# A change to a kernel

A Trainium2 kernel in raw Bass. Each change is traced through the code before it is run; then its result is given, and at the end why.

## The inputs

From the reference program:

~~~python
D_MODEL = 1024
BATCH = 1
SEQ = 512
DEPTH = 2
DEC_BATCH = 1
DEC_SEQ = 32
PAST_LEN = 256
CHUNK = 64
Q_BLOCK = 128
EPS = 1e-6
ROPE_BASE = 10000.0
F32 = jnp.float32
N_AB = DEPTH // 2
N_CD = DEPTH // 2
RET_HEADS = 4
RET_DK = 64
RET_DV = 128
SB_HEADS = 8
SB_DH = 64
BAND_HEADS = 8
BAND_DH = 64
BAND_CHUNKS = 8
BAND_WINDOW = BAND_CHUNKS * CHUNK
REL_CLIP = 128
SSD_HEADS = 8
SSD_P = 64
SSD_GROUPS = 2
SSD_N = 128
SSD_CONV = 4
SSD_INNER = SSD_HEADS * SSD_P
SSD_CONV_DIM = SSD_INNER + 2 * SSD_GROUPS * SSD_N
D_FF = 2816
RET_QK_W = RET_HEADS * RET_DK
RET_V_W = RET_HEADS * RET_DV
SB_W = SB_HEADS * SB_DH
BAND_W = BAND_HEADS * BAND_DH
AB_IN = 2 * RET_QK_W + 2 * RET_V_W + 3 * SB_W
AB_OUT = RET_V_W + SB_W
CD_IN = 3 * BAND_W + SSD_INNER + SSD_CONV_DIM + SSD_HEADS
CD_OUT = BAND_W + SSD_INNER
kernel_name = 'hybrid_streaming_encoder_step'
~~~

The reference program's inputs, by name, type and shape:

~~~text
x_prompt: float32 [1, 512, 1024]
x_sample: float32 [1, 32, 1024]
state_ret: float32 [1, 1, 4, 64, 128]
cache_sb_k: float32 [1, 1, 256, 8, 64]
cache_sb_v: float32 [1, 1, 256, 8, 64]
cache_band_k: float32 [1, 1, 256, 8, 64]
cache_band_v: float32 [1, 1, 256, 8, 64]
state_ssm: float32 [1, 1, 8, 64, 128]
state_conv: float32 [1, 1, 3, 1024]
norm_g: float32 [2, 3, 1024]
ffn_w_in: float32 [2, 2, 1024, 5632]
ffn_w_out: float32 [2, 2, 2816, 1024]
final_g: float32 [1024]
w_in_ab: float32 [1, 1024, 3072]
ret_gain: float32 [1, 512]
w_out_ab: float32 [1, 1024, 1024]
w_in_cd: float32 [1, 1024, 3080]
rel_bias: float32 [1, 8, 257]
conv_w: float32 [1, 4, 1024]
conv_b: float32 [1, 1024]
dt_bias: float32 [1, 8]
a_log: float32 [1, 8]
d_skip: float32 [1, 8]
ssd_gain: float32 [1, 512]
w_out_cd: float32 [1, 1024, 1024]
~~~

## The kernel

This version passes the check below. Parts that the changes do not touch are left out, as marked.

~~~python
from contextlib import ExitStack
import numpy as np
import concourse.bass as bass
from concourse import mybir
ALU = mybir.AluOpType
ACT = mybir.ActivationFunctionType
AXX = mybir.AxisListType.X
F32 = mybir.dt.float32
F32R = mybir.dt.float32r
P = 128
LP, LS = 512, 32
T = LP + LS
# ... lines 13 to 26 left out
TILES = LP // P
NORMS = 7
OFF = {0: 0, 1: 512, 3: 896, 2: 1024}
LEN = {j: LP - P * j for j in range(TILES)}
ZW = 1280
# ... lines 32 to 39 left out
def tables():
    c = np.zeros((P, NCONST), np.float64)
    r = np.arange(P)
    row, col = r[:, None], r[None, :]
# ... lines 44 to 50 left out
    same = row // 64 == col // 64
# ... lines 52 to 55 left out
    for h in range(RET_H):
# ... lines 57 to 59 left out
        half = slice(64 * (h % 2), 64 * (h % 2) + 64)
        at = C_QDEC + LS * (h // 2)
# ... lines 62 to 73 left out
def trunk(nc, ins, outs, ret_cdec):
    with ExitStack() as ctx:
        at = [(nc.sbuf_base + 63) // 64 * 64]
# ... lines 77 to 107 left out
        SC = DC * 0 + 2 * T * 4
        sq_t = place("sq_t", [4, T], F32, free_at)
        sk_t = place("sk_t", [4, T], F32, free_at + 8704)
        sv_n = place("sv_n", [5, 512], F32, free_at + 17408)
# ... lines 112 to 120 left out
        att = place("att", [ZW], F32, ssum_at)
# ... lines 122 to 124 left out
        ro = place("ro", [4, T], F32, a_at)
        rsq = place("rsq", [4, T], F32, a_at + 8704)
        se = [place("se0", [ZW], F32, tab_at + 8192), place("se1", [ZW], F32, tab_at),
              place("se2", [ZW], F32, u_at), place("se3", [ZW], F32, u_at + 23552)]
        sps = [place("sps0", [2, ZW], F32R, a_at + 4 * SC + 17408), place("sps1", [2, ZW], F32R, u_at + 5120)]
        cr = place("cr", [4, P], F32R, tg_at)
        CR_NEGT, CR_NEG1, CR_ID, CR_MASK = range(4)
        bq_t = place("bq_t", [4, T], F32, free_at)
        bk_t = place("bk_t", [4, T], F32, free_at + 8704)
        bv_n = place("bv_n", [5, 512], F32, free_at + 17408)
        bc_t = place("bc_t", [4, T], F32, a_at + 2 * SC)
        dtn = place("dtn", [5, 40], F32, free_at + 27648)
        cs = place("cs", [DC, 3], F32, a_at + 4 * SC + 28480)
        cnew = place("cnew", [DC, 2, 3], F32, a_at + 4 * SC + 28576)
        cd_end = free_at + 28448
        zs = place("zs", [4, T], F32, a_at + 4 * SC)
        xs_n = place("xs_n", [5, 512], F32, a_at + 4 * SC + 8704)
        b_n = place("b_n", [5, 256], F32, a_at + 4 * SC + 18944)
        xpad = place("xpad", [2, 550], F32, a_at + 4 * SC + 24064)
        cacc = place("cacc", [547], F32, a_at)
        dtda = place("dtda", [T], F32, a_at + SC)
        dtl = place("dtl", [T], F32, a_at + SC + 2176)
        dtr = place("dtr", [T], F32, sil_at)
        hl = place("hl", [SSD_H, P], F32, ssum_at)
        cbm = place("cbm", [SSD_G, P], F32, ssum_at + 4096)
        eg = place("eg", [2, 24], F32, ssum_at + 5120)
        ea = place("ea", [1], F32, ssum_at + 6400)
        seg = place("seg", [SSD_H, P], F32, tg_at)
        xd = place("xd", [512], F32, a_at)
        xw = place("xw", [512], F32, a_at + 2048)
        yn = place("yn", [512], F32, a_at + 4096)
        yt = place("yt", [512], F32, a_at + 6144)
        sst = place("sst", [2, 512], F32, a_at + 4 * SC + 24064)
        yq = place("yq", [4, T], F32, a_at + 4 * SC + 8704)
        yout = place("yout", [DC, T], F32, a_at)
        bqz = place("bqz", [4, 2, LS], F32, sil_at)
        bst = place("bst", [2, 3, 2], F32, sil_at + 1024)
        pr = [place("pr0", [2, 512], F32, ssum_at), place("pr1", [2, 512], F32, a_at + 36352)]
        pt = place("pt", [2, 512], F32, tg_at)
        bsm = place("bsm", [2, PAST + LS], F32, u_at)
        kb_t = place("kb_t", [4, PAST], F32, u_at + 10240)
        vb_n = place("vb_n", [2, 512], F32, u_at + 14336)
        assert max(ab_end, cd_end) <= nc.sbuf_usable_end, (ab_end, cd_end, nc.sbuf_usable_end)
        ps = ctx.enter_context(nc.psum_tensor("ps", [P, 8, 512], F32))
        psf = ps[:].rearrange("p b n -> p (b n)")
        def bank(b, lo=0, hi=512, r0=0, r1=P):
            return ps[r0:r1, b, lo:hi]
        def pair(b):
            return ps[:, b:b + 2, 0:HT]
        def halves(ap):
            return ap.rearrange("p (a b) -> p a b", a=2)
        def sem(name):
            return ctx.enter_context(nc.semaphore(name))
        def C(at_, n=P, r0=0, r1=P):
            return const[r0:r1, at_:at_ + n]
        x_loaded = [sem(f"x_loaded{m}") for m in range(DC)]
        par_loaded, const_loaded, tab_loaded = sem("par_loaded"), sem("const_loaded"), sem("tab_loaded")
        cache_loaded, bt_loaded, cdc_loaded = sem("cache_loaded"), sem("bt_loaded"), sem("cdc_loaded")
        raw_loaded = [sem("raw_loaded0"), sem("raw_loaded1")]
        w_high = sem("w_high")
        w_split = [sem("w_split0"), sem("w_split1")]
        prod_done = [sem("prod_done0"), sem("prod_done1")]
        evac = [sem("evac0"), sem("evac1")]
        u_high, u_ready = sem("u_high"), sem("u_ready")
        first_loaded, ones_ready, ss_part = sem("first_loaded"), sem("ones_ready"), sem("ss_part")
        sq_done, ss_added, ss_total, rms_root, rstd_ready = (
            sem("sq_done"), sem("ss_added"), sem("ss_total"), sem("rms_root"), sem("rstd_ready"))
        sil_done, glu_done, act_high, act_ready = (
            sem("sil_done"), sem("glu_done"), sem("act_high"), sem("act_ready"))
        out_done = sem("out_done")
        y_ready = sem("y_ready")
        dve_step, act_step, pool_step = sem("dve_step"), sem("act_step"), sem("pool_step")
        conv_src, tp_done, tp_free = sem("conv_src"), sem("tp_done"), sem("tp_free")
        rot_src, rot_done, rot_free, rg_ready = sem("rot_src"), sem("rot_done"), sem("rot_free"), sem("rg_ready")
        rs_done, rs_att, ro_done, ro_evac, ro_sq, ro_ss, ro_root, ret_mix, cr_ready = (
            sem("rs_done"), sem("rs_att"), sem("ro_done"), sem("ro_evac"), sem("ro_sq"), sem("ro_ss"),
            sem("ro_root"), sem("ret_mix"), sem("cr_ready"))
        kt_done, kd_ready, st_done, st_ready = sem("kt_done"), sem("kd_ready"), sem("st_done"), sem("st_ready")
        qs_ready, skv_out = sem("qs_ready"), [sem("skv_out0"), sem("skv_out1")]
        rqk_ready, half_done, half_free = sem("rqk_ready"), sem("half_done"), sem("half_free")
# ... lines 205 to 210 stand in the diff
        z_silu = sem("z_silu")
        g_done, g_exp, cb_done, hl_ready, seg_done, seg_exp, m_ready, xw_ready, y_done, y_sum, yt_done, yz_done = (
            sem("g_done"), sem("g_exp"), sem("cb_done"), sem("hl_ready"), sem("seg_done"), sem("seg_exp"),
            sem("m_ready"), sem("xw_ready"), sem("y_done"), sem("y_sum"), sem("yt_done"), sem("yz_done"))
        s_scaled, sst_ready, sst_loaded, yss_done, y_root, ssd_mix = (
            sem("s_scaled"), sem("sst_ready"), sem("sst_loaded"), sem("yss_done"), sem("y_root"), sem("ssd_mix"))
        bq_ready = sem("bq_ready")
        bs_done, b_max, b_exp, b_norm, bp_done, bp_copied, bo_done, band_mix, bt_masked = (
            sem("bs_done"), sem("b_max"), sem("b_exp"), sem("b_norm"), sem("bp_done"), sem("bp_copied"),
            sem("bo_done"), sem("band_mix"), sem("bt_masked"))
        y_sq, conv_left = sem("y_sq"), sem("conv_left")
        stages = []
        for f in range(2):
            stages += [(ins["wf_in"][f, 0], GC, DC), (ins["wf_out"][f, 0], DC // 2, GC),
                       (ins["wf_in"][f, 1], GC, DC), (ins["wf_out"][f, 1], DC // 2, GC)]
            if f == 0:
                stages += [(ins["w_ab"], 12, DC), (ins["w_abo"][0], DC // 2, DC // 2),
                           (ins["w_abo"][1], DC // 2, DC // 2)]
        for f in range(2, 4):
            stages += [(ins["wf_in"][f, 0], GC, DC), (ins["wf_out"][f, 0], DC // 2, GC),
                       (ins["wf_in"][f, 1], GC, DC), (ins["wf_out"][f, 1], DC // 2, GC)]
            if f == 2:
                stages += [(ins["w_bv"], 2, DC), (ins["w_dt"], 1, DC), (ins["w_cd"], 10, DC),
                           (ins["w_cdo"][0], DC // 2, DC // 2), (ins["w_cdo"][1], DC // 2, DC // 2)]
        STAGE = {}
        pairs, slot = 0, [0, 0]
        for n, (arr, count, K) in enumerate(stages):
            lone = arr is ins["w_dt"]
            STAGE[n] = (pairs, slot[0], slot[1], count, K, lone)
            pairs += count
            slot = [slot[0] + count, slot[1] + (0 if lone else count)]
        FFN_STAGE = [0, 7, 11, 20]
        AB_IN, AB_RET, AB_OUT, CD_V, CD_DT, CD_IN, CD_SSD, CD_OUT = 4, 5, 6, 15, 16, 17, 18, 19
        BAND = [(c, t) for c in range(3) for t in range(TILES)] + [(3, TILES)] + [(3, t) for t in range(TILES)]
        BAND_N = len(BAND)
        IN_AT = {0: 20, 1: 21, 2: 22, 3: 23}
        SECOND_AT = [6, 10, 15]
        FIRST_OUT = [p_ - 4 + sum(q < p_ for q in SECOND_AT) for p_ in range(BAND_N)]
# ... lines 249 to 254 stand in the diff
            if count >= 2:
                with eng.Fori(0, count // 2) as i:
                    for j in range(2):
                        body(2 * i + j, (first + j) % 2, i, j)
            if count % 2:
                body(count - 1, (first + count - 1) % 2, count // 2, 0)
        ctx.enter_context(nc.allow_non_contiguous_dma(reason="small tables"))
        block = ctx.enter_context(nc.Block())
        @block.sync
        def _(sp):
            for n, (arr, count, K) in enumerate(stages):
                first, c0, c1, _, _, lone = STAGE[n]
                width = (1 if lone else 2) * K * P
                def load(i, par_, *_):
                    sp.dma_start(wraw[:, par_, 0:width], arr[i]).then_inc(raw_loaded[par_], 16)
                def load_after(i, par_, *_):
                    sp.wait_ge(w_split[1], c1 + i - 1)
                    load(i, par_)
                if n == 0:
                    sp.dma_start(wraw[:, 0, 0:K * P], arr[0][:, 0:K * P]).then_inc(first_loaded, 16)
                    for m in range(1, DC, 2):
                        sp.dma_start(x[:, m, :], ins["x"][m]).then_inc(x_loaded[m], 16)
                    sp.dma_start(wraw[:, 0, K * P:2 * K * P], arr[0][:, K * P:2 * K * P]).then_inc(raw_loaded[0], 16)
                    sp.wait_ge(x_loaded[DC - 1], 16)
                    load(1, 1)
                    with sp.Fori(1, count // 2) as it:
                        for j in range(2):
                            load_after(2 * it + j, j)
                    load_after(count - 1, (count - 1) % 2)
                elif n == CD_IN:
                    for i in range(count):
                        if i == 1:
                            sp.wait_ge(w_split[0], c0)
                        sp.wait_ge(w_split[1], c1 + max(i - 1, 0))
                        load(i, (first + i) % 2)
                else:
                    pairs_loop(sp, n, load_after)
        @block.gpsimd
        def _(pool):
            high = ctx.enter_context(pool.register("highs"))
            pool.reg_mov(high, 0)
            for n, (arr, count, K) in enumerate(stages):
                first, c0, c1, _, _, lone = STAGE[n]
                per = 1 if lone else 2
                def split(i, par_, it, j):
                    start = n == 0 and isinstance(i, int) and i == 0
                    if not start:
                        pool.wait_ge(raw_loaded[par_], 16 * ((first + j) // 2 + 1 + it))
                    for s in range(per):
                        if start:
                            pool.wait_ge((first_loaded, raw_loaded[0])[s], 16)
                        if not isinstance(i, int) or (c0, c1)[s] + i:
                            pool.wait_ge(prod_done[s], (c0, c1)[s] + i)
                        pool.reg_add(high, high, 1)
                        raw = wraw[:, par_, s * K * P:(s + 1) * K * P]
                        nc.gpsimd.tensor_scalar(wh[:, s, 0:K * P], raw, 1.0, 1.0, ALU.mult,
                                                ALU.mult).then_inc(w_high, 1)
                        pool.wait_ge(w_high, pool.snap(high))
                        nc.gpsimd.tensor_tensor(wl[:, s, 0:K * P], raw, wh[:, s, 0:K * P].bitcast(F32),
                                                ALU.subtract).then_inc(w_split[s], 1)
                if n == 0:
                    split(0, 0, 0, 0)
                    split(1, 1, 0, 1)
                    with pool.Fori(1, count // 2) as it:
                        for j in range(2):
                            split(2 * it + j, j, it, j)
                    split(count - 1, (count - 1) % 2, count // 2, 0)
                else:
                    pairs_loop(pool, n, split)
        @block.tensor
        def _(pe):
            def product(s, c, K, act_t, ready, base, k0=0, mixes=None, b0=0):
                pe.wait_ge(w_split[s], c + 1)
                if not isinstance(c, int) or c:
                    pe.wait_ge(evac[s], c)
                for k in range(K):
                    if ready is not None:
                        pe.wait_ge(ready, mixes[k] if mixes else base + k + 1)
                    for w, parts in ((wh, (0, 1)), (wl, (0,))):
                        for part in parts:
# ... lines 335 to 340 left out
            def half_product(s, c, K, act_t, half, b):
                if half == 0:
                    pe.wait_ge(w_split[s], c + 1)
                for k in range(K):
                    for w, parts in ((wh, (0, 1)), (wl, (0,))):
                        for part in parts:
# ... lines 347 to 360 left out
            def run(stage, act_t, ready, base, lo=0, hi=None, body=None):
                _, c0, c1, count, K, _ = STAGE[stage]
                hi = count if hi is None else hi
                if hi - lo == 1:
                    product(0, c0 + lo, K, act_t, ready, base)
                    product(1, c1 + lo, K, act_t, ready, base)
# ... lines 367 to 369 left out
                with pe.Fori(lo, hi) as i:
                    product(0, c0 + i, K, act_t, ready, base)
                    product(1, c1 + i, K, act_t, ready, base)
                    if body:
                        body(i - lo)
# ... lines 375 to 379 left out
            def opening():
# ... lines 381 to 383 left out
                for k in range(K):
                    pe.wait_ge(u_ready, k + 1)
                    for w, parts in ((wh, (0, 1)), (wl, (0,))):
                        for part in parts:
# ... lines 388 to 468 left out
            def ret_scores(h):
# ... lines 470 to 473 left out
                else:
                    pe.wait_ge(rs_att, RET_SEQ[h - 1])
                pe.wait_ge(rqk_ready, 3 + c)
                for j in (0, 1, 3, 2):
                    last = nc.tensor.matmul(psf[:, OFF[j]:OFF[j] + LEN[j]],
                                            rqk[b:b + 64, 2 + c, j * P:(j + 1) * P], rqk[b:b + 64, c, j * P:LP],
                                            start=(j != 3), stop=True, skip_group_check=True)
                last.then_inc(rs_done, 1)
            def ret_scores_sample():
                pe.wait_ge(kd_ready, 4)
                pe.wait_ge(qs_ready, 1)
                for h in range(RET_H):
                    last = nc.tensor.matmul(bank(5, h * LS, (h + 1) * LS, 0, LS), rqk[:, 2 + h // 2, LP:T],
                                            qz[:, h // 2, h % 2, :], start=True, stop=True, skip_group_check=True)
                last.then_inc(rs_done, 1)
            def ret_out(h):
                pe.wait_ge(rs_att, RET_SEQ[h])
                if h == 0:
                    pe.wait_ge(evac[1], c1 + 7)
                else:
                    pe.wait_ge(ro_evac, RET_SEQ[h - 1])
                for j in range(TILES):
                    last = nc.tensor.matmul(bank(3, j * P, 512), rv_n[:, j, h * P:(h + 1) * P],
                                            att[:, OFF[j]:OFF[j] + LEN[j]], start=(j == 0), stop=(j == TILES - 1))
                last.then_inc(ro_done, 1)
            def ret_out_sample():
                pe.wait_ge(rs_att, 2)
                pe.wait_ge(cache_loaded, 16)
                pe.wait_ge(qs_ready, 1)
                for h in range(RET_H):
                    o = bank(5, P + h * LS, P + (h + 1) * LS)
                    nc.tensor.matmul(o, rv_n[0:LS, 4, h * P:(h + 1) * P], att_s[0:LS, h, :],
                                     start=True, stop=False, skip_group_check=True)
                    last = nc.tensor.matmul(o, s0[:, h // 2, :], qs[:, h // 2, h % 2, :],
                                            start=False, stop=True, skip_group_check=True)
                last.then_inc(ro_done, 1)
            def ret_sums(h):
                pe.wait_ge(ro_sq, RET_SEQ[h])
                if h == 0:
                    pe.wait_ge(kd_ready, 4)
                else:
                    pe.wait_ge(ro_root, h + 1)
                nc.tensor.matmul(bank(4), C(C_ONE), rsq[:, h, 0:LP], start=True, stop=True).then_inc(ro_ss, 1)
            def ret_sums_sample():
                pe.wait_ge(ro_sq, 2)
                nc.tensor.matmul(bank(5, 0, P), C(C_ONE), rsq[:, :, LP:T], start=True, stop=True).then_inc(ro_ss, 1)
            def ret_state():
                pe.wait_ge(ro_root, 1)
                for c in range(2):
                    for j in range(TILES):
                        for h in (2 * c, 2 * c + 1):
                            b = 64 * (h % 2)
                            nc.tensor.matmul(bank(5, c * P, (c + 1) * P, b, b + 64), kd[:, j, h * 64:(h + 1) * 64],
                                             rv_n[:, j, h * P:(h + 1) * P], start=(j == 0), stop=(j == TILES - 1),
                                             skip_group_check=True)
                for h in range(RET_H):
                    c, b = h // 2, 64 * (h % 2)
                    last = nc.tensor.matmul(bank(5, 256 + c * P, 256 + (c + 1) * P, b, b + 64),
                                            kd[0:LS, 4, h * 64:(h + 1) * 64],
                                            rv_n[0:LS, 4, h * P:(h + 1) * P], start=True, stop=True,
                                            skip_group_check=True)
                last.then_inc(st_done, 1)
            def stick_z(p_):
                h = HEADS[p_]
                B = 512 * 3 * (p_ % 2)
                if p_ == 0:
                    pe.wait_ge(rs_att, 5)
                    pe.wait_ge(evac[0], c0 + 11)
                    pe.wait_ge(cr_ready, 4)
                elif p_ == 1:
                    pe.wait_ge(ro_evac, 5)
                    pe.wait_ge(ro_root, 5)
                    pe.wait_ge(st_ready, 2)
                else:
                    pe.wait_ge(sb_w, p_ - 1)
                if p_ == 2:
                    pe.wait_ge(evac[1], c1 + 11)
                if p_ == 4:
                    pe.wait_ge(cache_loaded, 48)
                    pe.wait_ge(qs_ready, 2)
# ... lines 554 to 567 stand in the diff
                            at_ = B + 256 * kt + 2 * LS * c
                            nc.tensor.matmul(psf[:, at_:at_ + 2 * LS], kc_t[:, c, kt * P:(kt + 1) * P],
                                             sqz[:, c, :, :], start=(c == 0 and kt == 0), stop=False,
                                             skip_group_check=True)
                        at_ = B + 512 + 2 * LS * c
                        nc.tensor.matmul(psf[0:LS, at_:at_ + 2 * LS], sk_t[:, c, LP:T],
                                         sqz[:, c, :, :], start=(c == 0), stop=False,
                                         skip_group_check=True)
                    for hh in range(SB_H):
                        at_ = B + 512 + LS * hh
                        last = nc.tensor.matmul(psf[0:LS, at_:at_ + LS], C(C_ID, LS, 0, LS),
                                                C(C_MASKNEG, LS, 0, LS), start=False, stop=False,
                                                skip_group_check=True)
                last.then_inc(z_done, 1)
            def stick_cum(p_):
                h = HEADS[p_]
# ... lines 584 to 600 stand in the diff
                        n = P if kt < 2 else LS
                        o = psf[0:n, B + 256 * kt:B + 256 * (kt + 1)]
                        last = nc.tensor.matmul(o, C(C_NEGT, n, 0, n), S[0:n, 256 * kt:256 * (kt + 1)], start=False,
                                                stop=(kt == 2), skip_group_check=True)
                        for k2 in range(kt + 1, 3):
                            n2 = P if k2 < 2 else LS
                            nc.tensor.matmul(o, C(C_NEG1, n, 0, n2), S[0:n2, 256 * k2:256 * (k2 + 1)],
                                             start=False, stop=(k2 == 2), skip_group_check=True)
                last.then_inc(cum_done, 1)
            def stick_out(p_, before):
                two = (p_ - 1, p_)
                pe.wait_ge(sb_w, p_ + 1)
                if before:
# ... lines 614 to 627 stand in the diff
                pe.wait_ge(sb_w, p_ + 1)
                pe.wait_ge(so_mix, before)
                for c in range(4):
                    for kt in range(3):
                        n = P if kt < 2 else LS
                        for hh in (2 * c, 2 * c + 1):
                            b = 64 * (hh % 2)
                            v = vc_n[:, kt, hh * 64:(hh + 1) * 64] if kt < 2 else sv_n[0:LS, 4, hh * 64:(hh + 1) * 64]
                            at_ = 256 * kt + LS * hh
                            last = nc.tensor.matmul(bank(6, c * LS, (c + 1) * LS, b, b + 64), v,
                                                    W[0:n, at_:at_ + LS], start=(kt == 0), stop=(kt == 2),
                                                    skip_group_check=True)
                last.then_inc(so_done, 1)
            _, r0, r1, _, KR, _ = STAGE[AB_RET]
            def ret_product(j):
                m, half = j // 2, j % 2
                s, c = m % 2, (r0, r1)[m % 2] + m // 2
                if half:
                    pe.wait_ge(half_free, len(chunks) + m + 1)
                elif m == 0:
                    pe.wait_ge(half_free, len(chunks))
                    pe.wait_ge(ret_mix, 4)
                else:
                    q = m - 1
                    pe.wait_ge(evac[q % 2], (r0, r1)[q % 2] + q // 2 + 1)
                half_product(s, c, KR, a, half, 7)
            keys_turn(0)
            part_a(0)
            ret_scores(0)
            part_b(0)
            keys_turn(1)
            part_a(1)
            ret_out(0)
            ret_scores_sample()
            part_b(1)
            ret_scores(1)
            part_a(2)
            ret_out_sample()
            part_b(2)
            ret_out(1)
            part_a(3)
            ret_scores(2)
            ret_sums_sample()
            part_b(3)
            ret_sums(0)
            ret_state()
            part_a(4)
            ret_out(2)
            part_b(4)
            ret_scores(3)
            ret_sums(1)
            part_a(5)
            ret_out(3)
            part_b(5)
            ret_sums(2)
            part_a(6)
            ret_sums(3)
            part_b(6)
            part_a(7)
            stick_z(0)
            part_b(7)
            stick_z(1)
            part_a(8)
            part_b(8)
            stick_cum(0)
            part_a(9)
            part_b(9)
            stick_z(2)
            ret_product(0)
            ret_product(1)
            stick_cum(1)
            for p_ in range(2, LAST):
                stick_z(p_ + 1)
                ret_product(2 * p_ - 2)
                stick_cum(p_)
                ret_product(2 * p_ - 1)
                if p_ == 2:
                    stick_out(1, 0)
                elif p_ == 4:
                    stick_out(3, 1)
# ... lines 708 to 760 left out
            def ssd_sums(t):
                n = P if t < TILES else LS
                r = slice(t * P, t * P + n)
# ... lines 764 to 767 left out
                nc.tensor.matmul(bank(1, 0, 8, 0, n), C(C_LE, n, 0, n), da, start=True, stop=True,
                                 skip_group_check=True)
                nc.tensor.matmul(bank(1, 8, 16, 0, n), C(C_GT, n, 0, n), da, start=True, stop=True,
                                 skip_group_check=True)
                nc.tensor.matmul(bank(1, 16, 24), C(C_ONE, P, 0, n), da, start=True, stop=True,
                                 skip_group_check=True)
                for g in range(SSD_G):
                    last = nc.tensor.matmul(bank(1, 256 + g * P, 256 + g * P + n, 0, n), bc_t[:, g, r],
                                            bc_t[:, 2 + g, r], start=True, stop=True, skip_group_check=True)
                last.then_inc(cb_done, 1)
                pe.wait_ge(hl_ready, t + 1)
                for h in range(SSD_H):
                    last = nc.tensor.matmul(bank(2 + h // 4, (h % 4) * P, (h % 4) * P + n, 0, n),
                                            hl[0:n, h, 0:n], C(C_LE, n, 0, n), start=True, stop=True,
                                            skip_group_check=True)
                last.then_inc(seg_done, 1)
            def ssd_states(t):
                n = P if t < TILES else LS
                r = slice(t * P, t * P + n)
# ... lines 787 to 792 left out
                S = sst[:, 0 if t < TILES else 1, :]
                for g in range(SSD_G):
                    nc.tensor.matmul(bank(4, g * 256, (g + 1) * 256, 0, n), bc_t[:, 2 + g, r],
                                     S[:, g * 256:(g + 1) * 256], start=True, stop=True, skip_group_check=True)
                pe.wait_ge(xw_ready, t + 1)
                for g in range(SSD_G):
                    last = nc.tensor.matmul(bank(6, g * 256, (g + 1) * 256), b_n[0:n, t, g * P:(g + 1) * P],
                                            xw[0:n, g * 256:(g + 1) * 256], start=True, stop=True,
                                            skip_group_check=True)
                last.then_inc(s_scaled, 1)
            def ssd_out(t):
                n = P if t < TILES else LS
                pe.wait_ge(m_ready, t + 1)
                for h in range(SSD_H):
                    last = nc.tensor.matmul(bank(5, h * 64, (h + 1) * 64, 0, n), seg[0:n, h, 0:n],
                                            xd[0:n, h * 64:(h + 1) * 64], start=True, stop=True,
                                            skip_group_check=True)
# ... lines 810 to 826 left out
            def band_s(n):
                c, t = BAND[n]
                B = 2 + 2 * (n % 2)
# ... lines 830 to 835 left out
                if t < TILES:
                    w = (t + 1) * P
                    for e in range(2):
                        r = slice(64 * e, 64 * e + 64)
                        last = nc.tensor.matmul(bank(B + e, 0, w), bq_t[r, c, t * P:(t + 1) * P], bk_t[r, c, 0:w],
                                                start=True, stop=True)
                else:
                    pe.wait_ge(cdc_loaded, 64)
                    pe.wait_ge(bq_ready, 1)
                    for g in range(2):
                        for i in range(2):
                            nc.tensor.matmul(bank(B + g, 0, PAST, 64 * i, 64 * i + 64), bqz[:, 2 * g + i, :, :],
                                             kb_t[:, 2 * g + i, :], start=True, stop=True, skip_group_check=True)
                        for i in range(2):
                            last = nc.tensor.matmul(bank(B + g, PAST, PAST + LS, 64 * i, 64 * i + 64),
                                                    bqz[:, 2 * g + i, :, :], bk_t[:, 2 * g + i, LP:T],
                                                    start=True, stop=True, skip_group_check=True)
# ... lines 853 to 872 left out
            def band_out(n):
# ... lines 874 to 878 left out
                if t < TILES:
                    for j in range(t + 1):
                        for e in range(2):
                            h, b = 2 * c + e, 64 * e
                            last = nc.tensor.matmul(bank(1, t * P, (t + 1) * P, b, b + 64),
                                                    bv_n[:, j, h * 64:(h + 1) * 64], pt[:, e, j * P:(j + 1) * P],
                                                    start=(j == 0), stop=(j == t), skip_group_check=True)
                else:
                    for cc in range(4):
                        for j in range(3):
                            m = P if j < 2 else LS
                            for e in range(2):
                                h, b = 2 * cc + e, 64 * e
                                v = vb_n[:, j, h * 64:(h + 1) * 64] if j < 2 else bv_n[0:LS, 4, h * 64:(h + 1) * 64]
                                at_ = j * P + LS * (h % 4)
                                last = nc.tensor.matmul(bank(1, cc * LS, (cc + 1) * LS, b, b + 64), v,
                                                        pt[0:m, h // 4, at_:at_ + LS], start=(j == 0), stop=(j == 2),
                                                        skip_group_check=True)
# ... lines 897 to 953 left out
        def _(act):
# ... lines 955 to 989 left out
            def take_turned(dst, lo):
                act.wait_ge(tp_done, turned[0] + 1)
                nc.scalar.copy(dst[:, 0:TILES, lo:lo + P], bank(6).rearrange("p (t c) -> p t c", t=TILES))
                nc.scalar.copy(dst[0:LS, 4, lo:lo + P], bank(7, 0, P, 0, LS)).then_inc(tp_free, 1)
# ... lines 994 to 1004 left out
            for c in range(4):
                act.wait_ge(evac[c % 2], STAGE[AB_IN][1 + c % 2] + 2 + c // 2 + 1)
                act.dma_start(outs["sv"][c], tg[:, c % 2, :]).then_inc(skv_out[c % 2], 16)
                take_turned(sv_n, c * P)
# ... lines 1009 to 1037 left out
            def stick_parts(h):
                return [(slice(0, P), slice(0, ZW))] if h < SB_H else [
                    (slice(0, P), slice(0, 512)), (slice(0, LS), slice(512, 768))]
            def stick_ln(p_):
# ... lines 1042 to 1050 left out
                B = 512 * 3 * (p_ % 2)
                S = se[p_ % 4]
                for r, cc in stick_parts(HEADS[p_]):
                    last = nc.scalar.activation(S[r, cc], psf[r, B + cc.start:B + cc.stop], ACT.Abs)
                link(last)
                for r, cc in stick_parts(HEADS[p_]):
                    e = S[r, cc]
                    last = nc.scalar.activation(e, e, ACT.Exp, scale=-1.0)
                link(last)
                for r, cc in stick_parts(HEADS[p_]):
                    e = S[r, cc]
                    last = nc.scalar.activation(e, e, ACT.Ln, bias=par[r, P_EPS + 1:P_EPS + 2])
                last.then_inc(sb_ln, 1)
            def stick_w(p_):
                act.wait_ge(cum_done, p_ + 1)
                act.wait_ge(sb_sp, p_ + 1)
                B = 512 * 3 * (p_ % 2)
                S = se[p_ % 4]
                for r, cc in stick_parts(HEADS[p_]):
                    last = nc.scalar.activation(S[r, cc], psf[r, B + cc.start:B + cc.stop], ACT.Exp)
                last.then_inc(sb_w, 1)
            stick_ln(0)
            for p_ in range(LAST + 1):
# ... lines 1074 to 1080 left out
                if p_ == 4:
                    for c in range(4):
                        act.dma_start(outs["sk"][c], sk_t[:, c, :]).then_inc(out_done, 16)
# ... lines 1084 to 1196 left out
        def _(dve):
# ... lines 1198 to 1249 left out
            def ffn(f, n):
                inv_rms(n)
                for g in range(G):
# ... lines 1253 to 1255 left out
                    with dve.Fori(0, GC) as i:
# ... lines 1257 to 1262 left out
                        hi = a[:, bass.ds(i, 1), 0, :].rearrange("p a t -> p (a t)")
                        lo = a[:, bass.ds(i, 1), 1, :].rearrange("p a t -> p (a t)")
                        split(hi, lo, tg[:, 1, :], act_high, done + i + 1, act_ready)
# ... lines 1266 to 1305 left out
            def part(n, half):
                s, p_ = chunks[n]
                cols_ = slice(half * HT, (half + 1) * HT)
# ... lines 1309 to 1311 left out
                elif p_ < 10:
                    dst, factor = sq_t[:, 2 * (p_ - 8) + s, cols_], DH ** -0.5
                else:
                    dst, factor = sk_t[:, 2 * (p_ - 10) + s, cols_], 1.0
# ... lines 1316 to 1321 left out
            def ret_keys(c):
                dve.wait_ge(kt_done, c + 1)
                kdec = C(C_KDEC, 16).rearrange("p (t h) -> p t h", h=4)[:, :, 2 * c:2 * c + 2]
                V.tensor_tensor(kd[:, 0:TILES, c * P:(c + 1) * P].rearrange("p t (h d) -> p t h d", h=2),
                                bank(4).rearrange("p (t h d) -> p t h d", t=TILES, h=2),
                                kdec.unsqueeze(3).broadcast_to([P, TILES, 2, 64]), ALU.mult).then_inc(kd_ready, 1)
                ks = const[0:LS, C_KDEC + 16 + 2 * c:C_KDEC + 18 + 2 * c]
                V.tensor_tensor(kd[0:LS, 4, c * P:(c + 1) * P].rearrange("p (h d) -> p h d", h=2),
                                bank(5, 0, P, 0, LS).rearrange("p (h d) -> p h d", h=2),
                                ks.unsqueeze(2).broadcast_to([LS, 2, 64]), ALU.mult).then_inc(kd_ready, 1)
            RET_SEQ = [1, 3, 4, 5]
            def ret_att(h):
# ... lines 1334 to 1336 left out
                for j in range(TILES):
                    last = V.tensor_tensor(att[:, OFF[j]:OFF[j] + LEN[j]], psf[:, OFF[j]:OFF[j] + LEN[j]],
                                           tab[:, A_DEC + LP * h:A_DEC + LP * h + LEN[j]], ALU.mult)
# ... lines 1340 to 1373 left out
            def stick_parts(h):
                return [(slice(0, P), slice(0, ZW))] if h < SB_H else [
                    (slice(0, P), slice(0, 512)), (slice(0, LS), slice(512, 768))]
            def stick_log(p_):
                h = HEADS[p_]
                dve.wait_ge(sb_ln, p_ + 1)
                B = 512 * 3 * (p_ % 2)
                S = se[p_ % 4]
                for r, cc in stick_parts(h):
                    last = V.scalar_tensor_tensor(S[r, cc], psf[r, B + cc.start:B + cc.stop], 0.0, S[r, cc],
# ... lines 1384 to 1389 left out
            def stick_split(p_):
                if HEADS[p_] == SB_H:
                    return
                S = se[p_ % 4]
# ... lines 1394 to 1396 left out
                V.tensor_scalar(sps[p_ % 2][:, 0, :], S[:, :], 1.0, None, ALU.mult).then_inc(sb_high, 1)
                dve.wait_ge(sb_high, high[0])
                V.tensor_tensor(sps[p_ % 2][:, 1, :], S[:, :], sps[p_ % 2][:, 0, :].bitcast(F32),
# ... lines 1400 to 1413 left out
            def ret_add(j):
                m, half = j // 2, j % 2
                s = m % 2
                cols_ = slice(half * HT, (half + 1) * HT)
# ... lines 1418 to 1427 left out
            for i in range(2):
                r = slice(64 * i, 64 * i + 64)
# ... lines 1430 to 1452 left out
            for to, at_ in ((CR_NEGT, C_NEGT), (CR_NEG1, C_NEG1), (CR_ID, C_ID), (CR_MASK, C_MASKNEG)):
                V.tensor_scalar(cr[:, to, :], C(at_), 1.0, None, ALU.mult).then_inc(cr_ready, 1)
# ... lines 1455 to 1464 left out
            for i in range(2):
                r = slice(64 * i, 64 * i + 64)
                last = V.tensor_copy(sqz[r, :, i, :], sq_t[r, :, LP:T])
# ... lines 1468 to 1555 left out
            def part_evac(n):
                m, half = n // 2, n % 2
                s, p_ = chunks[m]
                cols_ = slice(half * HT, (half + 1) * HT)
# ... lines 1560 to 1567 left out
            def heads(ap, n, width=64):
                return ap.unsqueeze(2).broadcast_to([n, SSD_H, width])
            def head_rows(ap, n=P):
                return ap[0:n, :].rearrange("p (h d) -> p h d", h=SSD_H)
            def ssd_gates(t):
# ... lines 1573 to 1575 left out
                V.tensor_tensor(hl[0:n, :, 0:n], C(C_GT, n, 0, n).unsqueeze(1).broadcast_to([n, SSD_H, n]),
                                heads(dtn[0:n, t, 32:40], n, n), ALU.mult).then_inc(hl_ready, 1)
            def ssd_inputs(t):
# ... lines 1579 to 1587 left out
                link(V.tensor_tensor(cbm[0:n, :, 0:n], bank(1, 256, 512, 0, n).rearrange(
                    "p (g c) -> p g c", g=2)[:, :, 0:n], C(C_LE, n, 0, n).unsqueeze(1).broadcast_to(
                    [n, SSD_G, n]), ALU.mult))
                V.tensor_tensor(head_rows(yt, n), X3, heads(par[0:n, P_DSKIP:P_DSKIP + 8], n), ALU.mult)
            def ssd_matrix(t):
                n = P if t < TILES else LS
                dve.wait_ge(seg_exp, t + 1)
                for g in range(SSD_G):
                    sg = seg[0:n, 4 * g:4 * g + 4, 0:n]
                    last = V.tensor_tensor(sg, sg, cbm[0:n, g:g + 1, 0:n].broadcast_to([n, 4, n]), ALU.mult)
                last.then_inc(m_ready, 1)
            def ssd_sum(t):
                n = P if t < TILES else LS
                S = sst[:, 0 if t < TILES else 1, :]
# ... lines 1602 to 1609 left out
                V.tensor_tensor(head_rows(S), head_rows(S), heads(eg[:, t % 2, 16:24], P),
                                ALU.mult).then_inc(sst_ready, 1)
                dve.wait_ge(sst_ready, 2 * t + 1)
                V.tensor_tensor(S, bank(6), S, ALU.add).then_inc(sst_ready, 1)
# ... lines 1614 to 1664 left out
            def ssd_add(j):
                m, half = j // 2, j % 2
                s = m % 2
                cols_ = slice(half * HT, (half + 1) * HT)
# ... lines 1669 to 1674 left out
            def band_max(n):
                c, t = BAND[n]
                B = 2 + 2 * (n % 2)
# ... lines 1678 to 1683 left out
                for e in range(2):
                    bias = bt[:, 2 * c + e, (3 - t) * P:512] if t < TILES else bsm[:, e, :]
                    V.tensor_tensor_reduce(pr[n % 2][:, e, 0:w], bank(B + e, 0, w), bias, -1.0, 3e38,
# ... lines 1687 to 1697 left out
            def band_mix_(n):
                c, t = BAND[n]
                dve.wait_ge(bo_done, n + 1)
                if t < TILES:
                    src, hi, lo = bank(1), a[:, 4 + c, 0, 0:LP], a[:, 4 + c, 1, 0:LP]
                else:
                    src = bank(1, 0, P).rearrange("p (c q) -> p c q", c=4)
                    hi, lo = a[:, 4:8, 0, LP:T], a[:, 4:8, 1, LP:T]
                link(V.tensor_scalar(hi, src, 1.0, None, ALU.mult))
                V.tensor_tensor(lo, src, hi.bitcast(F32), ALU.subtract).then_inc(band_mix, 1)
# ... lines 1708 to 1713 left out
            for n in range(BAND_N):
# ... lines 1715 to 1726 left out
                if n == 4:
                    for i in range(2):
                        r = slice(64 * i, 64 * i + 64)
# ... lines 1730 to 1742 left out
def kernel(x_prompt, x_sample, state_ret, cache_sb_k, cache_sb_v, cache_band_k, cache_band_v,
# ... lines 1744 to 1815 left out
    def part(k, lo, hi):
        return np.ascontiguousarray(rows[k][lo:hi]).reshape(1, 1, hi - lo, 8, 64)
# ... lines 1818 to 1828 left out
~~~

## The check

Each version is built for the chip and then run in the instruction-level simulator with its race detector on. The run must end, and the outputs must be finite and agree with the reference within bounds. A version can fail by a data race, a semaphore race, a deadlock, NaN or inf, wrong values, a read of memory that it has not written, or a refusal by the build. The simulator fills memory that was never written with NaN and refuses most reads of bytes that still belong to an earlier tile.

## Change 1, to the kernel above

~~~diff
--- before.py
+++ after.py
@@ -205,6 +205,7 @@
         z_done, sb_ln, sb_sp, sb_high, cum_done, sb_w, so_done, so_mix = (
             sem("z_done"), sem("sb_ln"), sem("sb_sp"), sem("sb_high"), sem("cum_done"), sem("sb_w"),
             sem("so_done"), sem("so_mix"))
+        z_fifth = sem("z_fifth")
         conv_acc, conv_out, dt_evac, dt_ln, dt_ready, dtn_done, dtn_ready, a_neg = (
             sem("conv_acc"), sem("conv_out"), sem("dt_evac"), sem("dt_ln"), sem("dt_ready"), sem("dtn_done"),
             sem("dtn_ready"), sem("a_neg"))
@@ -249,6 +250,9 @@
         CD_CHUNKS = 12
         HALVES_AB, HALVES_CD = 10 + DC, 10 + DC + CD_CHUNKS
         HEADS = list(range(4)) + [SB_H] + list(range(4, SB_H))
+        UNIT = [[(3, 3), (3, 2), (3, 1), (3, 0), (0, 0)], [(2, 2), (2, 1), (2, 0), (1, 1), (1, 0)]]
+        def block_at(e, i):
+            return 512 * e + P * i if i < 4 else 1024 + P * e
         LAST = SB_H
         def pairs_loop(eng, n, body):
             first, _, _, count, _, _ = STAGE[n]
@@ -554,14 +558,25 @@
                     pe.wait_ge(evac[0], c0 + 12)
                     pe.wait_ge(evac[1], c1 + 12)
                 if h < SB_H:
-                    c, b = h // 2, 64 * (h % 2)
-                    for j in (0, 1, 3, 2):
-                        nc.tensor.matmul(psf[:, B + OFF[j]:B + OFF[j] + LEN[j]],
-                                         sk_t[b:b + 64, c, j * P:(j + 1) * P], sq_t[b:b + 64, c, j * P:LP],
-                                         start=(j != 3), stop=False, skip_group_check=True)
-                    for j in range(TILES):
-                        last = nc.tensor.matmul(psf[:, B + OFF[j]:B + OFF[j] + P], cr[:, CR_ID, :],
-                                                cr[:, CR_MASK, :], start=False, stop=False, skip_group_check=True)
+                    c, unit = h // 2, UNIT[h % 2]
+                    for n in range(5):
+                        for e, i in ((0, (n + 4) % 5), (1, n)):
+                            t, j = unit[i]
+                            r, o = slice(64 * e, 64 * e + 64), B + block_at(e, i)
+                            if (e, i) == (1, 4):
+                                pe.wait_ge(z_fifth, h + 1)
+                            last = nc.tensor.matmul(psf[:, o:o + P], sk_t[r, c, j * P:(j + 1) * P],
+                                                    sq_t[r, c, t * P:(t + 1) * P],
+                                                    start=(i == 0 or (i == 4 and e == 0)), stop=False,
+                                                    skip_group_check=True)
+                            if (e, i) == (0, 4):
+                                last.then_inc(z_fifth, 1)
+                    for e in range(2):
+                        for i, (t, j) in enumerate(unit):
+                            if t == j:
+                                o = B + block_at(e, i)
+                                last = nc.tensor.matmul(psf[:, o:o + P], cr[:, CR_ID, :], cr[:, CR_MASK, :],
+                                                        start=False, stop=False, skip_group_check=True)
                 else:
                     for c in range(4):
                         for kt in range(2):
@@ -584,17 +599,26 @@
                 B = 512 * 3 * (p_ % 2)
                 pe.wait_ge(sb_sp, p_ + 1)
                 if h < SB_H:
-                    for j in range(TILES):
-                        o = B + OFF[j]
-                        for part in range(2):
-                            S = sps[p_ % 2][:, part, :]
-                            last = nc.tensor.matmul(psf[:, o:o + LEN[j]], cr[:, CR_NEGT, :],
-                                                    S[:, OFF[j]:OFF[j] + LEN[j]], start=False,
-                                                    stop=(part == 1 and j == TILES - 1), skip_group_check=True)
-                            for jj in range(j + 1, TILES):
-                                last = nc.tensor.matmul(psf[:, o + P * (jj - j):o + LEN[j]], cr[:, CR_NEG1, :],
-                                                        S[:, OFF[jj]:OFF[jj] + LEN[jj]], start=False,
-                                                        stop=(part == 1 and jj == TILES - 1), skip_group_check=True)
+                    parts = [sps[p_ % 2][:, part, :] for part in range(2)]
+                    for lo, hi in ((0, 512), (512, 1024), (1024, ZW)):
+                        for S in parts:
+                            nc.tensor.matmul(psf[:, B + lo:B + hi], cr[:, CR_NEGT, :], S[:, lo:hi], start=False,
+                                             stop=False, skip_group_check=True)
+                    end = (4, 3)[h % 2]
+                    for n in range(1, end):
+                        for e in range(2):
+                            lo = 512 * e + P * (n - 1)
+                            for S in parts:
+                                o = psf[:, B + lo + P:B + 512 * e + P * end]
+                                last = nc.tensor.matmul(o.rearrange("p (n c) -> p n c", c=P), cr[:, CR_NEG1, :],
+                                                        S[:, lo:lo + P].unsqueeze(1).broadcast_to([P, end - n, P]),
+                                                        start=False, stop=(n == end - 1), skip_group_check=True)
+                    if h % 2:
+                        for S in parts:
+                            diag = S[:, 0:1024].rearrange("p (e c) -> p e c", e=2)[:, :, 3 * P:4 * P]
+                            last = nc.tensor.matmul(psf[:, B + 1024:B + ZW].rearrange("p (e c) -> p e c", e=2),
+                                                    cr[:, CR_NEG1, :], diag, start=False, stop=True,
+                                                    skip_group_check=True)
                 else:
                     S = se[p_ % 4]
                     for kt in range(3):
@@ -614,14 +638,14 @@
                     pe.wait_ge(so_mix, before)
                 else:
                     pe.wait_ge(evac[1], c1 + 12)
-                for j in range(TILES):
-                    for q in two:
-                        h = HEADS[q]
-                        b = 64 * (h % 2)
-                        last = nc.tensor.matmul(bank(6, j * P, 512, b, b + 64),
-                                                sv_n[:, j, h * 64:(h + 1) * 64],
-                                                se[q % 4][:, OFF[j]:OFF[j] + LEN[j]],
-                                                start=(j == 0), stop=(j == TILES - 1))
+                c = HEADS[p_] // 2
+                for q in two:
+                    for i, (t, j) in enumerate(UNIT[HEADS[q] % 2]):
+                        for e in range(2):
+                            h, b, at_ = 2 * c + e, 64 * e, block_at(e, i)
+                            last = nc.tensor.matmul(bank(6, t * P, (t + 1) * P, b, b + 64),
+                                                    sv_n[:, j, h * 64:(h + 1) * 64], se[q % 4][:, at_:at_ + P],
+                                                    start=(t == j), stop=(j == 0), skip_group_check=True)
                 last.then_inc(so_done, 1)
             def stick_out_sample(p_, before):
                 W = se[p_ % 4]
~~~

### Trace

1. The hunks in order.
- Semaphore `z_fifth` is added.
- `UNIT` and `block_at` are added. They give ten 128-column blocks, five for each of the heads e=0 and e=1 of a pair.
- `stick_z` now fills the three banks at B=0 or 1536 with one unit of both heads. It gains a wait and an increment of `z_fifth`.
- `stick_cum` now follows the new layout, with a broadcast moving operand and a strided one.
- `stick_out` reads `se[q % 4]` by blocks and writes bank 6 with new start/stop flags.

2. Coverage. `UNIT[0]` holds (3,3),(3,2),(3,1),(3,0),(0,0). `UNIT[1]` holds (2,2),(2,1),(2,0),(1,1),(1,0). Together these are all ten pairs with t>=j. `block_at` gives 0,128,256,384,1024 for e=0 and 512,640,768,896,1152 for e=1. That makes ten disjoint blocks filling exactly 0..1280 = `ZW`. The unchanged ACT and DVE passes take `slice(0, ZW)` whole, so they read only written columns. Both names are defined before the engine functions that use them.

3. `stick_z` order by hand.
- n=0: (e0,i4) to B+1024, then (e1,i0) to B+512.
- n=1: (e0,i0) to B, (e1,i1) to B+640.
- n=2: (e0,i1), (e1,i2).
- n=3: (e0,i2), (e1,i3).
- n=4: (e0,i3) to B+384, (e1,i4) to B+1152.

Every block comes once. Key block j is stationary and query block t is moving, so the rows are keys and the columns queries, as in the removed lines.

4. Do two row tiles meet in one bank? e=0 uses partitions 0:64 and e=1 uses 64:128. The Trainium skill's PSUM page says TensorE writes from different row tiles into one bank and quadrant collide. Banks B/512 and B/512+1 each see only one row tile. Bank B/512+2 sees both: (e0,i4) and (e1,i4). Between them stands `pe.wait_ge(z_fifth, h + 1)`, met by the increment attached to the (e0,i4) matmul itself, which fires on completion. The mask matmuls that follow span all 128 rows. The removed code also issued 64-row scores and then full-row masks in the same banks. That pair is not the measured case of two row tiles of one tiling mode, and MATMULs complete in program order.

5. `z_fifth` values. `HEADS` is 0,1,2,3,8,4,5,6,7. Only h<8 increments. After h=0 the value is 1, and after h=3 it is 4. The sample head adds nothing. h=4 waits for 5, and h=7 waits for 8. Each wait needs exactly its own call's increment, issued four trips earlier on the same queue. One producer and ordered counts leave no ambiguous wait and no cycle.

6. Do start flags destroy anything? `start=(i == 0 or (i == 4 and e == 0))`. Bank B gets its start at (e0,i0), and i1..i3 find clear bits and overwrite. Bank B+512 does the same from (e1,i0). Bank B+1024 starts at (e0,i4). (e1,i4) finds its columns clear and overwrites them, leaving e0's columns alone. Each start is the first write to its bank in the call.

7. Masks. For `t == j`, unit 0 gives i=0 and i=4, and unit 1 gives i=0 (2,2) and i=3 (1,1). These are both heads' diagonals, all in columns whose bits are set, so the mask adds. No diagonal is missed.

8. Old contents and source readiness. The waits at the head of `stick_z` are kept: `rs_att` 5 for banks 0-2, `ro_evac`/`ro_root`/`st_ready` for 3-5, then `sb_w` >= p_-1. For p_=2 that is `sb_w` 1, meaning head position 0's last read of banks 0-2 is done. Does a unit read another chunk of q or k? `c = h // 2` is the same chunk as before, only both partition halves of it. h=0 needs k chunk 0 (`evac[0]`, c0+11), and h=2 needs chunk 1 (`evac[1]`, c1+11). The `+ 12` waits for later chunks are kept. The line bearing the condition over those is `if p_ == 4:`.

9. `stick_cum`, even h, `end`=4. Three NEGT matmuls of 512, 512 and 256 columns each stay in one bank and cover every block's own triangle. n=1 takes block 0 (key 3) into blocks 1..3. n=2 takes block 1 (key 2) into 2..3. n=3 takes block 2 (key 1) into 3. Block i therefore gets all later keys of query 3. Block (0,0) needs none.

10. Odd h, `end`=3. n=1 takes (2,2) into (2,1),(2,0). n=2 takes (2,1) into (2,0). The output stops at B+512e+384, so (1,1) is not touched. The last pair takes `[:, :, 3 * P:4 * P]`, source columns 384 and 896, which are (1,1) of e0 and e1. It goes into 1024 and 1152, which are (1,0) of each. The e order matches.

11. Operand legality. The moving operand `[P, end - n, P]` has middle step 0 and at most 384 columns. The output is the same shape and contiguous in one bank. The strided source is [P,2,128] with step 512 along the free dimension. Dim 0 carries the partitions in both. `cr` and `sps` are both F32R. The Trainium skill sets no bar on a repeated read in a moving operand, and nothing printed refuses it. Some uncertainty about the builder remains here.

12. Is `last` the final matmul? Even h: `last` is n=3, e=1, second part, the last one issued. Odd h: it is the second `diag` matmul. Completion in program order makes `cum_done` cover everything. In even units bank B+1024 never gets stop=True. The PSUM page states that `last_mm` has no observable effect, and `stick_ln` already reads these banks mid-group under `skip_group_check=True`. A `stop` before the second part in a bank is equally without effect on the bits.

13. `stick_out`. `c = HEADS[p_] // 2`: p_=1 gives 0, p_=3 gives 1, p_=6 gives 2, p_=8 gives 3. `two` holds the even head's position, then the odd one's: (5,6) means heads 4 and 5. So `UNIT` index 0 goes with the first slot and 1 with the second, matching what was written. The sample at position 4 is never in a pair.

14. Does a start in bank 6 wipe an open sum? For one half: (3,3) starts, (3,2),(3,1),(3,0) add, then (0,0) starts. t=3 is finished by then, and only bits are cleared. Next (2,2) starts, two adds follow, (1,1) starts, and (1,0) adds. Groups in one half never overlap. The other head's groups sit in other quadrants, since b is 0 or 64, and the zero region covers only the quadrants written. All four t ranges get written in both halves.

15. Lifetimes. `stick_out` still waits for `sb_w` >= p_+1, and so for both slots. It reads the same `se` slots and `sv_n` heads as before. The `before` and evac waits are unchanged, and `so_done` hangs on the last matmul.

16. Weighing. The riskiest new access is e=1's fifth score block in the bank that e=0's row tile wrote, and `pe.wait_ge(z_fifth, h + 1)` closes it. Next comes the broadcast moving operand, whose shapes and types agree. The sums equal the former ones block by block. No fault is found, so the forecast is that this version should pass.

Verdict before the run: it passes the check (chance of passing: 87 in 100).

### Result

The version passed the check. It also gave the right result on a Trainium2 chip.

## Why change 1 passed

A near version failed with a data race:

~~~text
PsumBankConflict: PSUM bank conflict (core 0): PE WRITE(ps) and the earlier PE WRITE(ps) both use PSUM bank 2, partitions 0-31, and nothing orders them: the earlier instruction is PE instruction #4346 and engine PE is only synchronized with PE instructions through #4321. PSUM collision: two Tensor Engine matmuls from different row tiles (stationary operands at SBUF partitions 0 and 64, tiling mode 64x128) write the same PSUM bank quadrant (partitions 0-127 and 0-127) without ordering. The PE array runs different row tiles of one tiling mode concurrently; on trn2 this is NRT error 1004 (PSUM_COLLISION) at 4 or more fp32 columns per matmul and silently wrong sums at 1-2 columns.
[cut]
~~~

From that version to this one:

~~~diff
--- before.py
+++ after.py
@@ -206,4 +206,5 @@
             sem("z_done"), sem("sb_ln"), sem("sb_sp"), sem("sb_high"), sem("cum_done"), sem("sb_w"),
             sem("so_done"), sem("so_mix"))
+        z_fifth = sem("z_fifth")
         conv_acc, conv_out, dt_evac, dt_ln, dt_ready, dtn_done, dtn_ready, a_neg = (
             sem("conv_acc"), sem("conv_out"), sem("dt_evac"), sem("dt_ln"), sem("dt_ready"), sem("dtn_done"),
@@ -563,7 +564,12 @@
                             t, j = unit[i]
                             r, o = slice(64 * e, 64 * e + 64), B + block_at(e, i)
-                            nc.tensor.matmul(psf[:, o:o + P], sk_t[r, c, j * P:(j + 1) * P],
-                                             sq_t[r, c, t * P:(t + 1) * P], start=(i == 0 or (i == 4 and e == 0)),
-                                             stop=False, skip_group_check=True)
+                            if (e, i) == (1, 4):
+                                pe.wait_ge(z_fifth, h + 1)
+                            last = nc.tensor.matmul(psf[:, o:o + P], sk_t[r, c, j * P:(j + 1) * P],
+                                                    sq_t[r, c, t * P:(t + 1) * P],
+                                                    start=(i == 0 or (i == 4 and e == 0)), stop=False,
+                                                    skip_group_check=True)
+                            if (e, i) == (0, 4):
+                                last.then_inc(z_fifth, 1)
                     for e in range(2):
                         for i, (t, j) in enumerate(unit):
~~~

The weakest place is the third bank of each stick set. `block_at` gives the fifth blocks of both heads the columns `1024 + P * e`, so with B=0 both land in PSUM bank 2. One score matmul has its operands on partitions 0:64, the other on 64:128: two different row tiles. The other two banks each receive score writes from one row tile only.

The rule comes from the message and from the Trainium skill's PSUM page: two TensorE writes from different row tiles of one tiling mode into one bank and quadrant collide unless they are ordered, and program order alone does not order them. The near version issued the pair with nothing between except other matmuls. Its message names bank 2, stationary partitions 0 and 64, and mode 64x128. That fits the (0, 4) and (1, 4) blocks; it prints no source line, but the wait added between exactly these two matmuls is what removed the fault.

Here `last.then_inc(z_fifth, 1)` sits on the (0, 4) matmul, and `pe.wait_ge(z_fifth, h + 1)` stands before (1, 4). Heads 0 to 7 each increment once, in that order, and the sample position does not, so the wait needs precisely its own call's write to have completed. Apart from the semaphore's declaration, this wait and increment are the only functional difference between the two versions. The passing version also gave the right result on a chip.

The trace in hindsight. Step 4 decided it, with step 5 for the counts: it found the one bank that both row tiles write and the wait that orders them.

Step 9 is false in one number: "Three NEGT matmuls of 512, 512 and 256 columns". The code runs three column ranges times two parts, so six matmuls; the sums it argues for are unaffected.

Step 11 left open whether the builder takes the broadcast and strided moving operands; the pass settles that, and the chip run gave right values with them. Step 13's cases p_=6 and p_=8 rest on `stick_out` calls that are not printed.

To carry over. When a change puts matmuls with operands on partitions 0:64 and 64:128 into one PSUM bank and the same output partitions, look between them for an explicit drain or a wait that implies the earlier matmul is complete, such as one on a semaphore that the earlier matmul itself increments; TensorE program order does not suffice.
